# A change to a kernel

A Trainium2 kernel in raw Bass. Each change is traced through the code before it is run; then its result is given, and at the end why.

## The inputs

From the reference program:

~~~python
D_MODEL = 1024
BATCH = 1
SEQ = 4096
DEPTH = 1
DEC_BATCH = 1
DEC_SEQ = 64
PAST_LEN = 512
CHUNK = 64
GROUP_W = D_MODEL // 4
D_MIX = 4 * GROUP_W
N_SPLITS = 11
IN_COLS = N_SPLITS * GROUP_W
CONV_A_W = 3
CONV_B_W = 31
POOL_WINDOWS = (2, 4, 8, 16)
POOL_GROUPS = len(POOL_WINDOWS)
POOL_CH = GROUP_W // POOL_GROUPS
POOL_HIST = max(POOL_WINDOWS) - 1
N_MEM = 256
MEM_HEADS = 4
MEM_HEAD_DIM = GROUP_W // MEM_HEADS
EPS = 1e-6
kernel_name = 'hymba_conv_pool_memory_streaming_encoder'
_drawn_inputs = setup_inputs
def setup_inputs(seed: int = 0) -> dict:
    key = jax.random.key(seed)
    ks = jax.random.split(key, 24)
    f = jnp.float32
    nrm = lambda k, shape, scale: jax.random.normal(k, shape, f) * scale
    return {
        'x_prompt': nrm(ks[0], (BATCH, SEQ, D_MODEL), 1.0),
        'x_sample': nrm(ks[1], (DEC_BATCH, DEC_SEQ, D_MODEL), 1.0),
        'mem_prompt': nrm(ks[2], (BATCH, N_MEM, D_MODEL), 1.0),
        'state_conv_a': nrm(ks[3], (DEPTH, DEC_BATCH, CONV_A_W - 1, GROUP_W), 1.0),
        'state_conv_b': nrm(ks[4], (DEPTH, DEC_BATCH, CONV_B_W - 1, GROUP_W), 1.0),
        'state_pool': nrm(ks[5], (DEPTH, DEC_BATCH, POOL_HIST, GROUP_W), 1.0),
        'cache_mem_k': nrm(ks[6], (DEPTH, DEC_BATCH, N_MEM, MEM_HEADS, MEM_HEAD_DIM), 1.0),
        'cache_mem_v': nrm(ks[7], (DEPTH, DEC_BATCH, N_MEM, MEM_HEADS, MEM_HEAD_DIM), 1.0),
        'norm_g': 1.0 + nrm(ks[8], (DEPTH, D_MODEL), 0.05),
        'w_in': nrm(ks[9], (DEPTH, D_MODEL, IN_COLS), D_MODEL ** -0.5),
        'conv_a_w': nrm(ks[10], (DEPTH, CONV_A_W, GROUP_W), CONV_A_W ** -0.5),
        'conv_b_w': nrm(ks[11], (DEPTH, CONV_B_W, GROUP_W), CONV_B_W ** -0.5),
        'conv_b_bias': nrm(ks[12], (DEPTH, GROUP_W), 0.02),
        'ln_b_g': 1.0 + nrm(ks[13], (DEPTH, GROUP_W), 0.05),
        'ln_b_b': nrm(ks[14], (DEPTH, GROUP_W), 0.02),
        'pool_w': nrm(ks[15], (DEPTH, POOL_GROUPS, POOL_CH, POOL_CH), POOL_CH ** -0.5),
        'pool_bias': nrm(ks[16], (DEPTH, GROUP_W), 0.02),
        'pool_scale': 1.0 + nrm(ks[17], (DEPTH, GROUP_W), 0.1),
        'mem_norm_g': 1.0 + nrm(ks[18], (DEPTH, D_MODEL), 0.05),
        'w_mem_k': nrm(ks[19], (DEPTH, D_MODEL, GROUP_W), D_MODEL ** -0.5),
        'w_mem_v': nrm(ks[20], (DEPTH, D_MODEL, GROUP_W), D_MODEL ** -0.5),
        'w_out': nrm(ks[21], (DEPTH, D_MIX, D_MODEL), D_MIX ** -0.5),
        'final_norm_g': 1.0 + nrm(ks[22], (D_MODEL,), 0.05),
    }
def setup_inputs(seed=0):
    import zlib
    import numpy as np
    out = dict(_drawn_inputs(seed))
    spreads = {}
    factors = {'state_pool': 2.917,
     'conv_b_bias': 8.0,
     'ln_b_g': 5.349,
     'ln_b_b': 21.346,
     'pool_bias': 8.0,
     'state_conv_a': 2.729,
     'cache_mem_k': 3.6,
     'cache_mem_v': 2.778,
     'pool_scale': 3.488}
    for name, (base, spread) in spreads.items():
        noise = np.random.default_rng([zlib.crc32(name.encode()), seed]).standard_normal(out[name].shape)
        drawn = base * np.exp(spread * noise) if base else spread * noise
        out[name] = __import__('jax').numpy.asarray(drawn.astype(out[name].dtype))
    for name, factor in factors.items():
        out[name] = (out[name] * factor).astype(out[name].dtype)
    return out
~~~

## The kernel

This version passes the check below. Parts that the changes do not touch are left out, as marked.

~~~python
from contextlib import ExitStack
import concourse.bass as bass
from concourse import mybir
F32 = mybir.dt.float32
F32R = mybir.dt.float32r
F16 = mybir.dt.float16
BF16 = mybir.dt.bfloat16
I32 = mybir.dt.int32
ACT = mybir.ActivationFunctionType
ALU = mybir.AluOpType
AX = mybir.AxisListType
P = 128
D = 1024
KT = D // P
GW = 256
CT = GW // P
# ... lines 17 to 20 left out
CHUNKS = SEQ // N
LAST = CHUNKS - 1
TA, TB, HP = 3, 31, 15
HA, HB = TA - 1, TB - 1
HEADS, HD, NMEM = 4, 64, 256
PAIRS, MT = HEADS // 2, NMEM // P
WINDOWS = (2, 4, 8, 16)
EPS = 1e-6
HALF = 512
# ... lines 30 to 32 left out
SLOTS = ["b_a", "b_v", "x_q", "c_u", "a_c", "a_x", "a_b", "a_g", "mix", "b_g", "zf", "c_g", "x_g",
         "zb", "t0", "t1", "t2", "t3"]
# ... lines 35 to 39 left out
    FIRST += [f"w{_n + AHEAD}"] if _n + AHEAD < NG else []
FIRST += ["zb", "n0", "n1", "n2", "n3"]
NFIRST = len(FIRST)
# ... lines 43 to 49 stand in the diff
MAGIC = 0x5F3759DF
NEWTON = 3
RSQRT = 4 + 2 * NEWTON
# ... lines 53 to 56 left out
def encoder_program(nc, x_prompt, x_sample, mem_prompt, state_conv_a, state_conv_b, state_pool,
# ... lines 58 to 62 left out
    with ctx:
        def sb(name, shape, dt=F32):
            return ctx.enter_context(nc.sbuf_tensor(name, shape, dt))
        def sem(name):
# ... lines 67 to 76 stand in the diff
        y_lo = sb("y_lo", [P, KT, N], F32R)
        xb = sb("xb", [P, D])
        ob = sb("ob", [P, 2, D])
        kt_hi = sb("kt_hi", [P, PAIRS, NMEM], F32R)
        kt_lo = sb("kt_lo", [P, PAIRS, NMEM], F32R)
        v_hi = sb("v_hi", [P, MT, PAIRS, 3 * HD], F32R)
        v_lo = sb("v_lo", [P, MT, PAIRS, 3 * HD], F32R)
        probs = sb("probs", [P, 2, 2, NMEM])
        kv = probs[:, :, :, :].rearrange("p b h m -> p b (h m)")
        pt_hi = sb("pt_hi", [P, 2, MT, N], F32R)
        pt_lo = sb("pt_lo", [P, 2, MT, N], F32R)
# ... lines 88 to 93 left out
        gate = sb("gate", [P, 3, CT, N])
        dq_hi = sb("dq_hi", [P, CT, N], F32R)
        dq_lo = sb("dq_lo", [P, CT, N], F32R)
# ... lines 97 to 113 stand in the diff
        tiny = sb("tiny", [P, CT])
        w_sq = sb("w_sq", [P, FT])
        w_exp = sb("w_exp", [P, FT])
# ... lines 117 to 129 left out
        U = [ctx.enter_context(nc.psum_tensor(f"u{b}", [P, HALF], F32)) for b in range(3)]
        sps = ctx.enter_context(nc.psum_tensor("sps", [P, 2, HALF], F32))
        qps = ctx.enter_context(nc.psum_tensor("qps", [P, 2, HALF], F32))
        ops = ctx.enter_context(nc.psum_tensor("ops", [P, HALF], F32))
# ... lines 134 to 137 left out
            def at(self, i, k):
                return i * self.per + k
        def signal(name, per=1):
            return Signal(name, per)
        def needed(value):
            return type(value) is not int or value > 0
        c_in, ident_ok, consts_ok, ctr, cev, pw_in, pw_ok = (
            signal(n) for n in ("c_in", "ident_ok", "consts_ok", "ctr", "cev", "pw_in", "pw_ok"))
        ramp_s, zero_ok, gf_in = signal("ramp_s"), signal("zero_ok"), signal("gf_in")
        mt_ready = signal("mt_ready")
        first_in = [signal(f"first_in{j}") for j in range(4)]
        w_in_ok = [signal(f"w_in_ok{g}") for g in range(NG)]
        gx_in, gm_in, gsq_ok, gx_ok, tiny_ok = (signal(n) for n in ("gx_in", "gm_in", "gsq_ok", "gx_ok", "tiny_ok"))
        wsq_ok, wscl_ok, whi_ok, wlo_ok = (signal(n) for n in ("wsq_ok", "wscl_ok", "whi_ok", "wlo_ok"))
        kw_in = [signal(f"kw_in{b}") for b in range(4)]
        mn_hi, mn_lo, kw_hi, kw_lo, kvp, kv_ok, kv_in, ktp, kt_h, kt_l, v_h, v_l = (
            signal(n) for n in ("mn_hi", "mn_lo", "kw_hi", "kw_lo", "kvp", "kv_ok", "kv_in", "ktp",
                                "kt_h", "kt_l", "v_h", "v_l"))
        st_in, stp, st_ok, stored_st = (signal(n) for n in ("st_in", "stp", "st_ok", "stored_st"))
        x_in = signal("x_in", 32)
        x_sq, x_v, x_scaled = signal("x_sq", 2), signal("x_v", 2 * RSQRT), signal("x_scaled", 2)
        h_hi_ok, h_lo_ok = signal("h_hi_ok", 4), signal("h_lo_ok", 4)
        u_ready = signal("u_ready", len(SLOTS))
        s_ready, pt_ready, pv_ready, o_piece = signal("s_ready", 2), signal("pt_ready", 2), signal("pv_ready", 2), signal("o_piece", PIECES)
        hist_ok, sig_ok, glu_ok, conv_step = signal("hist_ok", 3), signal("sig_ok"), signal("glu_ok"), signal("conv_step", 2 * TB)
        bn_s, ln_v, zt_ok, zs_ok, bg_ok, yb_ok = (
            signal("bn_s", 2), signal("ln_v", RSQRT + 2 * NEWTON), signal("zt_ok"),
            signal("zs_ok"), signal("bg_ok"), signal("yb_ok"))
        ac_ok, va_ok, conv_a, ag_ok, ya_ok = signal("ac_ok"), signal("va_ok"), signal("conv_a", 4 * CT), signal("ag_ok"), signal("ya_ok")
        cu_ok, win_ok, d_ok, d_hi, d_lo, mix_ok, cg_ok, yc_ok = (
            signal("cu_ok"), signal("win_ok", 4), signal("d_ok"), signal("d_hi"), signal("d_lo"),
            signal("mix_ok"), signal("cg_ok"), signal("yc_ok"))
        q_hi, q_lo, nmax_ok, exp_ok, rcp_ok, p_ok = (
# ... lines 171 to 178 stand in the diff
            if type(i) is int and i == 0:
                n = FIRST.index(name)
                return n + 1, U[n % 3]
            k = SLOTS.index(name)
            if type(i) is int and i == CHUNKS:
                return NFIRST + len(SLOTS) * (CHUNKS - 1) - 2 + k + 1, U[(NFIRST - 2 + k) % 3]
            return (i - 1) * len(SLOTS) + NFIRST + k + 1, U[(NFIRST + k) % 3]
        EMPTIED = {"b_a": (sig_ok, 1), "b_v": (glu_ok, 1), "x_q": (q_lo, 1), "c_u": (cu_ok, 1),
                   "a_c": (ac_ok, 1), "a_x": (va_ok, 1), "a_b": (conv_a, 4 * CT), "a_g": (ag_ok, 1),
                   "mix": (mix_ok, 1), "b_g": (bg_ok, 1), "zf": (zt_ok, 1), "c_g": (cg_ok, 1),
                   "x_g": (xg_ok, 1), "zb": (zs_ok, 1)}
        EMPTIED |= {f"w{g}": (wscl_ok, 3 * g + 1) for g in range(NG)}
        def emptied(i, name):
            if type(i) is int and i == 0:
# ... lines 193 to 198 left out
            else:
                k = SLOTS.index(name)
                order = SLOTS[:-2] if type(i) is int and i == CHUNKS else SLOTS
# ... lines 202 to 213 left out
        w_out_v = w_out[0].rearrange("(k p) (h c) -> h k p c", p=P, c=HALF)
        def pos(name):
            return ORDER.index(name) * CT
# ... lines 217 to 223 stand in the diff
            return w_raw(j).rearrange("p k c -> p (k c)")
        block = ctx.enter_context(nc.Block())
        @block.sync
        def _(sp):
# ... lines 228 to 230 left out
            def load_memory_weights(k):
                if k >= 4:
                    sp.wait_ge(kw_lo.sem, k - 3)
                sp.dma_start(raw[:, k % 4, 0:GW], w_mem_k[0, k * P:(k + 1) * P, :]).then_inc(kw_in[k % 4].sem, 16)
                sp.dma_start(raw[:, k % 4, GW:2 * GW], w_mem_v[0, k * P:(k + 1) * P, :]).then_inc(kw_in[k % 4].sem, 16)
# ... lines 236 to 245 left out
            sp.dma_start(gm[:, :], mem_norm_g[0].partition_broadcast(P)).then_inc(gm_in.sem, 16)
            load_split(2)
            load_split(3)
            sp.wait_ge(u_ready.sem, FIRST.index("t1") + 1)
# ... lines 250 to 262 left out
            for k in range(4, KT):
                load_memory_weights(k)
            sp.wait_ge(kw_lo.sem, KT)
            load_split(NG - 1)
            sp.wait_ge(kv_ok.sem, 2)
            for dst, off in ((new_k, 0), (new_v, GW)):
                sp.dma_start(dst[0, 0].rearrange("(t p) h d -> p t (h d)", p=P), kv[:, :, off:off + GW]).then_inc(kv_in.sem, 16)
            def store_states(k, outs):
                sp.wait_ge(st_ok.sem, 2 * k + 2)
                (a, b, c) = outs
# ... lines 273 to 296 stand in the diff
                            sp.dma_start(kv_s[:, :, off:off + GW], src[0, 0].rearrange("(t p) h d -> p t (h d)", p=P)).then_inc(kv_in.sem, 16)
                        sp.dma_start(z[0:HB, 0, :], state_conv_b[0, 0]).then_inc(st_in.sem, 16)
                        sp.dma_start(z[0:HP, 1, :], state_pool[0, 0]).then_inc(st_in.sem, 16)
                        sp.dma_start(yc[0:HA, 1, :], state_conv_a[0, 0]).then_inc(st_in.sem, 16)
                    if q == 8 and x_next is not None:
# ... lines 302 to 307 stand in the diff
                if type(i) is int and i >= LAST:
                    store_states(i - LAST, ((new_a_p, new_b_p, new_c_p), (new_a_s, new_b_s, new_c_s))[i - LAST])
# ... lines 310 to 312 left out
            def prompt_chunk(i, here, nxt, after):
                sync_chunk(i, N, [x_prompt[0, bass.ds(h, P), :] for h in here], [y_prompt[0, bass.ds(h, P), :] for h in here],
# ... lines 315 to 320 stand in the diff
            prompt_chunk(LAST - 1, [(LAST - 1) * N, (LAST - 1) * N + P], LAST * N + P, None)
            prompt_chunk(LAST, [LAST * N, LAST * N + P], None, None)
# ... lines 323 to 328 left out
        def _(pe):
            def three(out, a_hi, a_lo, b_hi, b_lo, first, last):
                nc.tensor.matmul(out, a_hi, b_hi, start=first, stop=False)
                nc.tensor.matmul(out, a_hi, b_lo, start=False, stop=False)
                return nc.tensor.matmul(out, a_lo, b_hi, start=False, stop=last)
            def transposes(i, names, j, rows=xb):
                m = j[1]
                pe.wait_ge(x_scaled.sem, j[0] + 1)
                for h, name in enumerate(names):
# ... lines 338 to 340 left out
                    _, bank = slot(i, name)
# ... lines 342 to 344 left out
                    ins.then_inc(u_ready.sem, 1)
            def weight_sums(g):
# ... lines 347 to 349 left out
                _, bank = slot(0, f"w{g}")
                nc.tensor.matmul(bank[:, 0:CT], ones[:, :], tiny[:, :], start=True, stop=False)
                pe.wait_ge(wsq_ok.sem, CT * (g + 1))
                nc.tensor.matmul(bank[:, 0:CT], ones[:, :], w_sq[:, CT * g:CT * g + CT], start=False,
                                 stop=True).then_inc(u_ready.sem, 1)
            def project(i, n, name):
# ... lines 356 to 358 left out
                _, bank = slot(i, name)
                if name == ORDER[0]:
                    pe.wait_ge(h_lo_ok.sem, h_lo_ok.at(i, 4 if n == N else 2))
                for c in range(CT):
                    if type(i) is int and i == 0:
# ... lines 364 to 368 left out
                ins.then_inc(u_ready.sem, 1)
            def scores(i, n, p):
                nt = len(tiles(n))
                if p == 0:
                    pe.wait_ge(q_lo.sem, q_lo.at(i, 1))
                    if not (type(i) is int and i == 0):
                        pe.wait_ge(r_ok.sem, r_ok.at(i, -2))
# ... lines 376 to 385 left out
            def probs_t(i, n, p):
                nt = len(tiles(n))
                if p == 0:
                    if not (type(i) is int and i == 0):
                        pe.wait_ge(r_ok.sem, r_ok.at(i, 0))
# ... lines 391 to 399 left out
                ins.then_inc(pt_ready.sem, 1)
# ... lines 401 to 412 left out
            def mix(i, n):
# ... lines 414 to 416 left out
                _, bank = slot(i, "mix")
                pe.wait_ge(d_lo.sem, d_lo.at(i, 1))
                if type(i) is int and i == 0:
# ... lines 420 to 423 left out
                ins.then_inc(u_ready.sem, 1)
            def z_rows(i, n):
# ... lines 426 to 428 left out
                _, bank = slot(i, "zf")
                pe.wait_ge(conv_step.sem, conv_step.at(i, 2 * TB))
                for t, t0, m in tiles(n):
                    for c in range(CT):
                        ins = nc.tensor.transpose(bank[0:m, t * GW + c * P:t * GW + (c + 1) * P],
                                                  z[:, c, t0:t0 + m], ident[:, :])
                ins.then_inc(u_ready.sem, 1)
            def z_back(i, n):
                free = emptied(i, "zb")
                if free:
                    pe.wait_ge(*free)
                _, bank = slot(i, "zb")
                pe.wait_ge(zt_ok.sem, zt_ok.at(i, 1))
                for t, t0, m in tiles(n):
                    for c in range(CT):
                        ins = nc.tensor.transpose(bank[:, c * N + t0:c * N + t0 + m],
                                                  zt[0:m, t, c * P:(c + 1) * P], ident[0:m, 0:m])
                ins.then_inc(u_ready.sem, 1)
            def out_half(i, n, half, nxt=None):
                banks = sps if half == 0 else qps
                if half == 0:
                    pe.wait_ge(exp_ok.sem, exp_ok.at(i, 4 if n == N else 2))
                else:
                    pe.wait_ge(pt_lo_ok.sem, pt_lo_ok.at(i, 4))
                for a in range(KT):
# ... lines 454 to 461 stand in the diff
                    ins.then_inc(o_piece.sem, 1)
                    if half == 1 and a == 5 and type(i) is int and i == LAST:
                        keys_t(1)
                    if nxt and a == 5:
                        transposes(i, *nxt)
            def keys_t(k):
                if k == 0:
                    pe.wait_ge(kv_ok.sem, 2)
                else:
                    pe.wait_ge(kv_in.sem, 64)
                    pe.wait_ge(yx_ok.sem, yx_ok.at(LAST, 1))
                for p in range(PAIRS):
                    for t in range(MT):
                        ins = nc.tensor.transpose(ops[:, p * NMEM + t * P:p * NMEM + (t + 1) * P],
                                                  (kv, kv_s)[k][:, t, p * P:(p + 1) * P], ident[:, :])
# ... lines 477 to 484 left out
            def memory_products():
                pe.wait_ge(mn_lo.sem, 4)
                for k in range(KT):
                    pe.wait_ge(kw_lo.sem, k + 1)
                    for t in range(MT):
                        ins = three(sps[:, t, :], y_hi[:, k, t * P:(t + 1) * P], y_lo[:, k, t * P:(t + 1) * P],
                                    wo_hi[:, k % WST, :], wo_lo[:, k % WST, :], k == 0, k == KT - 1)
                    ins.then_inc(kvp.sem, 1)
            def chunk(i, n, nxt):
                first = type(i) is int and i == 0
                def prj(name):
                    project(i, n, name)
                    g = ORDER.index(name) + AHEAD
                    if first and g < NG:
                        weight_sums(g)
                project(i, n, "b_a")
                if first:
# ... lines 502 to 530 left out
                if nxt:
                    transposes(i, *nxt[0])
                out_half(i, n, 0)
                out_half(i, n, 1, nxt[1] if len(nxt) > 1 else None)
            def states_out(n):
                for src, ln, b, off in ((glu, HB, 0, 0), (cu, HP, 0, GW), (va, HA, 1, 0)):
# ... lines 537 to 550 left out
            def next_tiles(i, names=("t0", "t1", "t2", "t3")):
                return [(names[0:2], (2 * i + 4, P)), (names[2:4], (2 * i + 5, P))]
            chunk(0, N, next_tiles(0, ("n0", "n1", "n2", "n3")))
            with pe.Fori(1, LAST) as i:
                chunk(i, N, next_tiles(i))
            chunk(LAST, N, [(("t0", "t1"), (2 * LAST + 4, SAMPLE))])
            states_out(N)
            pe.wait_ge(kt_l.sem, 2)
            pe.wait_ge(st_in.sem, 48)
            for c in range(CT):
                nc.tensor.transpose(ops[:, c * P:c * P + HB], z[0:HB, 0, c * P:(c + 1) * P], ident[0:HB, 0:HB])
# ... lines 562 to 567 left out
            pe.wait_ge(r_ok.sem, r_ok.at(CHUNKS, 2))
            states_out(SAMPLE)
        @block.scalar
        def _(act):
            def at(i, name):
                n, bank = slot(i, name)
                act.wait_ge(u_ready.sem, n)
                return bank[:, :].rearrange("p (c n) -> p c n", c=CT)
# ... lines 576 to 581 left out
            def squares(j, m, i=0, rows=xb, loaded=None):
                act.wait_ge(loaded or x_in.sem, 16 if loaded else 16 * (j - 3))
                if needed(j):
                    act.wait_ge(x_v.sem, RSQRT * j)
                if needed(o_sq.at(i, 0)):
                    act.wait_ge(o_sq.sem, o_sq.at(i, 0))
                nc.scalar.activation(junk[0:m, :], rows[0:m, :], ACT.Square,
                                     accum_out=X_SQ[0:m, 0:1]).then_inc(x_sq.sem, 1)
            def rows_hi(i, names, j, t, m):
                for h, name in enumerate(names):
                    n, bank = slot(i, name)
# ... lines 593 to 603 stand in the diff
                    if j > 1:
                        act.wait_ge(wsq_ok.sem, j - 1)
                    nc.scalar.activation(junkw[:, j % 2, :], w_flat(j), ACT.Square, accum_out=w_sq[:, j:j + 1]).then_inc(wsq_ok.sem, 1)
            def w_high(g):
# ... lines 608 to 610 left out
                for j in (CT * g, CT * g + 1):
                    nc.scalar.activation(w_hi[:, j], w_raw(j), ACT.Copy, scale=w_scl[:, j:j + 1]).then_inc(whi_ok.sem, 1)
            def exps(i, n, p):
                nt = len(tiles(n))
                for t, t0, m in tiles(n):
# ... lines 616 to 618 left out
                    if s >= 2:
                        act.wait_ge(pt_ready.sem, pt_ready.at(i, (s - 2) // nt + 1))
                    elif type(i) is int and i == 0:
                        act.wait_ge(kv_in.sem, 32)
                        act.wait_ge(v_l.sem, 1)
                    else:
                        act.wait_ge(pt_ready.sem, pt_ready.at(i, 0))
                        if type(i) is int and i == CHUNKS:
# ... lines 627 to 632 left out
            def probs_hi(i, n, p):
                act.wait_ge(pt_ready.sem, pt_ready.at(i, p + 1))
                if needed(pv_ready.at(i, p)):
                    act.wait_ge(pv_ready.sem, pv_ready.at(i, p))
                for h in range(2):
                    src = qps[:, h, :].rearrange("p (k n) -> p k n", k=MT)[:, :, 0:n]
                    nc.scalar.activation(pt_hi[:, h, :, 0:n], src, ACT.Copy).then_inc(pt_hi_ok.sem, 1)
            def y_high(i, n, k, src, s):
                act.wait_ge(s.sem, s.at(i, 1))
                nc.scalar.activation(y_hi[:, k:k + CT, 0:n], src, ACT.Copy).then_inc(y_hi_ok.sem, 1)
            def keys_values_hi(k):
                act.wait_ge(ktp.sem, k + 1)
                if k == 1:
                    act.wait_ge(pv_ready.sem, pv_ready.at(LAST, 2))
                if k == 0:
                    act.wait_ge(zero_ok.sem, 3)
                nc.scalar.activation(kt_hi[:, :, :], ops[:, :].rearrange("p (a m) -> p a m", a=PAIRS), ACT.Copy,
                                     scale=HD ** -0.5).then_inc(kt_h.sem, 1)
                for t in range(MT):
                    src = (kv, kv_s)[k][:, t, GW:2 * GW].rearrange("p (a h d) -> p a h d", a=PAIRS, h=2)
                    dst = v_hi[:, t].rearrange("p a (s d) -> p a s d", s=3)[:, :, 0::2, :]
                    ins = nc.scalar.activation(dst, src, ACT.Copy)
                ins.then_inc(v_h.sem, 1)
            def states_ok(k):
                act.wait_ge(stp.sem, 2 * k + 1)
                nc.scalar.activation(ya[0:HB, 0, :], sps[0:HB, 0, 0:GW], ACT.Copy)
                nc.scalar.activation(ya[0:HP, 1, :], sps[0:HP, 0, GW:2 * GW], ACT.Copy).then_inc(st_ok.sem, 1)
                nc.scalar.activation(yc[0:HA, 0, :], sps[0:HA, 1, 0:GW], ACT.Copy).then_inc(st_ok.sem, 1)
            def memory_hi(t):
                for h in range(2):
                    src = mem_t[2 * t + h].rearrange("p (k c) -> p k c", k=4)
                    act.wait_ge(mt_ready.sem, 2 * t + h + 1)
                    nc.scalar.activation(y_hi[:, 4 * h:4 * h + 4, t * P:(t + 1) * P], src, ACT.Copy).then_inc(mn_hi.sem, 1)
            def kw(k):
                b = k % 4
                act.wait_ge(kw_in[b].sem, 32 * (k // 4 + 1))
                if needed(k - WST + 1):
                    act.wait_ge(kvp.sem, k - WST + 1)
                nc.scalar.activation(wo_hi[:, k % WST, :], raw[:, b, :], ACT.Copy).then_inc(kw_hi.sem, 1)
            def chunk(i, n, nxt):
                first = type(i) is int and i == 0
# ... lines 674 to 690 left out
                if nxt:
                    squares(nxt[0][1], nxt[0][3], i)
                scaled_out(i, n, "x_q", dq_hi[:, :, 0:n], ACT.Copy, q_hi)
                prepare(2)
                if first:
                    for k in range(4, KT):
                        kw(k)
                    act.wait_ge(pw_in.sem, 64)
                    nc.scalar.activation(pw_hi[:, :, :], ya[:, 0, :].rearrange("p (c m) -> p c m", c=CT), ACT.Copy).then_inc(pw_ok.sem, 1)
                    act.wait_ge(kvp.sem, KT)
                    nc.scalar.activation(kv[:, :, :], sps[:, :, :], ACT.Copy).then_inc(kv_ok.sem, 2)
                act.wait_ge(hist_ok.sem, hist_ok.at(i, 3))
                if needed(d_ok.at(i, 0)):
                    act.wait_ge(d_ok.sem, d_ok.at(i, 0))
                scaled_out(i, n, "c_u", cu[:, :, HP:HP + n], ACT.Copy, cu_ok)
                prepare(3)
                if first:
                    keys_values_hi(0)
                exps(i, n, 0)
                scaled_out(i, n, "a_c", gate[:, 1, :, 0:n], ACT.Copy, ac_ok)
# ... lines 711 to 714 left out
                act.wait_ge(d_ok.sem, d_ok.at(i, 1))
                act.wait_ge(s_ready.sem, s_ready.at(i, 2))
                nc.scalar.activation(dq_hi[:, :, 0:n], yc[:, :, 0:n], ACT.Copy).then_inc(d_hi.sem, 1)
# ... lines 718 to 728 left out
                act.wait_ge(glu_ok.sem, glu_ok.at(i, 1))
                scaled_out(i, n, "b_g", gate[:, 0, :, 0:n], ACT.Silu, bg_ok)
# ... lines 731 to 738 stand in the diff
                u = at(i, "zb")
                for c in range(CT):
                    ins = nc.scalar.activation(z[:, c, 0:n], u[:, c, 0:n], ACT.Silu,
                                               scale=cst[:, c, R_LNG:R_LNG + 1], bias=cst[:, c, R_LNB:R_LNB + 1])
                ins.then_inc(zs_ok.sem, 1)
# ... lines 744 to 757 stand in the diff
                    act.wait_ge(o_v.sem, o_v.at(i, 0))
                for t, _, m in tiles(n):
                    if needed(o_sq.at(i, t)):
                        act.wait_ge(o_sq.sem, o_sq.at(i, t))
                    if nxt:
                        act.wait_ge(x_sq.sem, nxt[-1][1] + 1)
                    nc.scalar.activation(junk[0:m, :], ob[0:m, t, :], ACT.Square,
                                         accum_out=O_SQ[0:m, t:t + 1]).then_inc(o_sq.sem, 1)
                if type(i) is int and i >= LAST:
                    states_ok(i - LAST)
            squares(0, P, rows=ob[:, 0], loaded=first_in[0].sem)
            act.wait_ge(gx_in.sem, 16)
            nc.scalar.activation(junkw[:, 0, :], gx[:, :], ACT.Square, accum_out=G_SQ).then_inc(gsq_ok.sem, 1)
            squares(1, P, rows=ob[:, 1], loaded=first_in[1].sem)
            act.wait_ge(gsq_ok.sem, 1)
            w_squares(0)
            rows_hi(0, ("t0", "t1"), 0, 0, P)
            w_squares(1)
            rows_hi(0, ("t2", "t3"), 1, 1, P)
            w_high(0)
            act.wait_ge(ctr.sem, 1)
            nc.scalar.activation(cst[:, :, :], ops[:, 0:CT * NR].rearrange("p (c r) -> p c r", c=CT), ACT.Copy).then_inc(cev.sem, 1)
            squares(2, P, loaded=first_in[2].sem)
            w_squares(2)
            squares(3, P, rows=ob[:, 0], loaded=first_in[3].sem)
# ... lines 783 to 787 left out
            with act.Fori(1, LAST) as i:
                chunk(i, N, next_tiles(i))
            chunk(LAST, N, [(("t0", "t1"), 2 * LAST + 4, 0, SAMPLE)])
            chunk(CHUNKS, SAMPLE, [])
        @block.vector
        def _(dve):
            def at(i, name):
                n, bank = slot(i, name)
                dve.wait_ge(u_ready.sem, n)
                return bank[:, :].rearrange("p (c n) -> p c n", c=CT)
            def rsqrt(s, i, k, sq, v, w, y, mul, add=EPS):
                if needed(s.at(i, k)):
# ... lines 800 to 815 left out
            def rows_rms(j, m):
                dve.wait_ge(x_sq.sem, j + 1)
                if needed(j):
                    dve.wait_ge(x_scaled.sem, j)
                rsqrt(x_v, 0, RSQRT * j, X_SQ[0:m, 0:1], X_V[0:m, 0:1], X_SH[0:m, 0:1], X_Y[0:m, 0:1], 1.0 / D)
            def rows_scale(j, m, gain=gx, rows=xb):
                dve.wait_ge(x_v.sem, RSQRT * (j + 1))
                nc.vector.scalar_tensor_tensor(rows[0:m, :], rows[0:m, :], X_Y[0:m, 0:1], gain[0:m, :],
                                               ALU.mult, ALU.mult).then_inc(x_scaled.sem, 1)
            def rows_lo(i, names, hi_base, t, m):
                for h, name in enumerate(names):
                    n, bank = slot(i, name)
                    dve.wait_ge(h_hi_ok.sem, hi_base + h + 1)
# ... lines 829 to 838 stand in the diff
                                        ALU.bitwise_and).then_inc(gx_ok.sem, 1)
                dve.wait_ge(gx_ok.sem, 1)
# ... lines 841 to 845 left out
            def w_scale(g):
                n, bank = slot(0, f"w{g}")
                o = slice(CT * g, CT * g + CT)
                dve.wait_ge(u_ready.sem, n)
# ... lines 850 to 856 left out
            def w_low(g):
                dve.wait_ge(wscl_ok.sem, 3 * g + 3)
                for j in (CT * g, CT * g + 1):
# ... lines 860 to 862 left out
                    nc.vector.scalar_tensor_tensor(w_lo[:, j].rearrange("p k c -> p (k c)"), w_flat(j), w_scl[:, j:j + 1],
                                                   w_hi[:, j].rearrange("p k c -> p (k c)"),
                                                   ALU.mult, ALU.subtract).then_inc(wlo_ok.sem, 1)
# ... lines 866 to 897 left out
            def probs_lo(i, n, p):
                for h in range(2):
                    dve.wait_ge(pt_hi_ok.sem, pt_hi_ok.at(i, 2 * p + h + 1))
                    src = qps[:, h, :].rearrange("p (k n) -> p k n", k=MT)[:, :, 0:n]
                    nc.vector.tensor_tensor(pt_lo[:, h, :, 0:n], src, pt_hi[:, h, :, 0:n].bitcast(F32), ALU.subtract).then_inc(pt_lo_ok.sem, 1)
            def memory_lo(t):
                for h in range(2):
# ... lines 905 to 907 left out
                    nc.vector.tensor_tensor(y_lo[o], src, y_hi[o].bitcast(F32), ALU.subtract).then_inc(mn_lo.sem, 1)
            def kw(k):
                b = k % 4
                dve.wait_ge(kw_hi.sem, k + 1)
                nc.vector.tensor_tensor(wo_lo[:, k % WST, :], raw[:, b, :],
                                        wo_hi[:, k % WST, :].bitcast(F32), ALU.subtract).then_inc(kw_lo.sem, 1)
            def chunk(i, n, nxt):
                first = type(i) is int and i == 0
# ... lines 916 to 957 left out
                if first:
# ... lines 959 to 962 left out
                    nc.vector.tensor_tensor(pw_lo[:, :, :], ya[:, 0, :].rearrange("p (c m) -> p c m", c=CT),
                                            pw_hi[:, :, :].bitcast(F32), ALU.subtract).then_inc(pw_ok.sem, 1)
# ... lines 965 to 987 left out
                ins.then_inc(d_ok.sem, 1)
# ... lines 989 to 1003 left out
                nc.vector.tensor_tensor(dq_lo[:, :, 0:n], yc[:, :, 0:n], dq_hi[:, :, 0:n].bitcast(F32), ALU.subtract).then_inc(d_lo.sem, 1)
# ... lines 1005 to 1032 left out
                if needed(zt_ok.at(i, 0)):
                    dve.wait_ge(zt_ok.sem, zt_ok.at(i, 0))
                n_zf, bank = slot(i, "zf")
                dve.wait_ge(u_ready.sem, n_zf)
                for t, _, m in tiles(n):
                    ins = nc.vector.bn_stats(bn6[0:m, t, :], bank[0:m, t * GW:(t + 1) * GW])
# ... lines 1039 to 1048 left out
                rsqrt(ln_v, i, 0, mv[0:m0, 0:nt, 1], L_V[0:m0, 0:nt], L_SH[0:m0, 0:nt], L_Y[0:m0, 0:nt], 1.0)
                dve.wait_ge(ln_v.sem, ln_v.at(i, 4 + 2 * NEWTON * nt))
                for t, _, m in tiles(n):
# ... lines 1052 to 1059 stand in the diff
                                        gate[:, 2, :, 0:n], ALU.mult).then_inc(yx_ok.sem, 1)
                dve.wait_ge(zs_ok.sem, zs_ok.at(i, 1))
                dve.wait_ge(bg_ok.sem, bg_ok.at(i, 1))
# ... lines 1063 to 1080 stand in the diff
                dve.wait_ge(o_sq.sem, o_sq.at(i, nt))
                if needed(o_ok.at(i, 0)):
                    dve.wait_ge(o_ok.sem, o_ok.at(i, 0))
                rsqrt(o_v, i, 0, O_SQ[0:m0, 0:nt], O_V[0:m0, 0:nt], O_SH[0:m0, 0:nt], O_Y[0:m0, 0:nt], 1.0 / D)
# ... lines 1085 to 1090 left out
            def add_half(i, n, half):
                banks = sps if half == 0 else qps
                dve.wait_ge(o_piece.sem, o_piece.at(i, (half + 1) * KT))
                for t, _, m in tiles(n):
                    if half == 0:
                        dve.wait_ge(res_in[t].sem, res_in[t].at(i, 16))
                    c = slice(half * HALF, (half + 1) * HALF)
                    nc.vector.tensor_tensor(ob[0:m, t, c], banks[0:m, t, :], ob[0:m, t, c], ALU.add).then_inc(r_ok.sem, 1)
            def keys_values_lo(k):
                dve.wait_ge(kt_h.sem, k + 1)
                nc.vector.scalar_tensor_tensor(kt_lo[:, :, :], ops[:, :].rearrange("p (a m) -> p a m", a=PAIRS),
                                               HD ** -0.5, kt_hi[:, :, :].bitcast(F32), ALU.mult, ALU.subtract).then_inc(kt_l.sem, 1)
                dve.wait_ge(v_h.sem, k + 1)
                for t in range(MT):
                    src = (kv, kv_s)[k][:, t, GW:2 * GW].rearrange("p (a h d) -> p a h d", a=PAIRS, h=2)
                    hi = v_hi[:, t].rearrange("p a (s d) -> p a s d", s=3)[:, :, 0::2, :]
                    lo = v_lo[:, t].rearrange("p a (s d) -> p a s d", s=3)[:, :, 0::2, :]
                    ins = nc.vector.tensor_tensor(lo, src, hi.bitcast(F32), ALU.subtract)
                ins.then_inc(v_l.sem, 1)
# ... lines 1110 to 1124 left out
            rows_rms(0, P)
            gain_scale()
            rows_scale(0, P, gx, ob[:, 0])
            rows_rms(1, P)
            rows_scale(1, P, gx, ob[:, 1])
            rows_lo(0, ("t0", "t1"), 0, 0, P)
            w_scale(0)
            rows_lo(0, ("t2", "t3"), 2, 1, P)
# ... lines 1133 to 1136 left out
            rows_rms(2, P)
            dve.wait_ge(gm_in.sem, 16)
            rows_scale(2, P, gm)
            w_low(1)
            rows_rms(3, P)
            rows_scale(3, P, gm, ob[:, 0])
# ... lines 1143 to 1146 left out
            with dve.Fori(1, LAST) as i:
                chunk(i, N, next_tiles(i))
            chunk(LAST, N, [(2 * LAST + 4, 4 * LAST + 4, SAMPLE, 0, ("t0", "t1"))])
# ... lines 1150 to 1160 left out
        def _(pool):
            def y_low(i, n, k, src, a):
                pool.wait_ge(y_hi_ok.sem, y_hi_ok.at(i, a + 1))
                nc.gpsimd.tensor_tensor(y_lo[:, k:k + CT, 0:n], src, y_hi[:, k:k + CT, 0:n].bitcast(F32),
                                        ALU.subtract).then_inc(y_lo_ok.sem, 1)
# ... lines 1166 to 1173 stand in the diff
                pool.wait_ge(win_ok.sem, win_ok.at(i, 2))
                nc.gpsimd.tensor_tensor(sa[:, 1, 6:S2 + n], sb_[:, 1, 4:S4 + n], sb_[:, 1, 0:S4 + n - 4], ALU.add).then_inc(win_ok.sem, 1)
                pool.wait_ge(win_ok.sem, win_ok.at(i, 3))
                r = slice(HD, P)
                last = nc.gpsimd.tensor_tensor(sb_[r, 1, S4:S4 + n], sa[r, 1, S2:S2 + n], sa[r, 1, S2 - 8:S2 + n - 8], ALU.add)
                if first:
                    last.then_inc(ramp_s.sem, 1)
                    pool.wait_ge(ramp_s.sem, 5)
                    nc.gpsimd.tensor_tensor(sa[0:HD, :, S2:S2 + 16], sa[0:HD, :, S2:S2 + 16], ramp[0:HD], ALU.mult)
# ... lines 1183 to 1203 left out
            with pool.Fori(1, LAST) as i:
                chunk(i, N)
            chunk(LAST, N)
# ... lines 1207 to 1210 left out
_OUTS = [(1, SEQ, D), (1, SAMPLE, D), (1, 1, HA, GW), (1, 1, HB, GW), (1, 1, HP, GW),
         (1, 1, NMEM, HEADS, HD), (1, 1, NMEM, HEADS, HD), (1, 1, HA, GW), (1, 1, HB, GW), (1, 1, HP, GW)]
# ... lines 1213 to 1227 left out
~~~

## The check

Each version is built for the chip and then run in the instruction-level simulator with its race detector on. The run must end, and the outputs must be finite and agree with the reference within bounds. A version can fail by a data race, a semaphore race, a deadlock, NaN or inf, wrong values, a read of memory that it has not written, or a refusal by the build. The simulator fills memory that was never written with NaN and refuses most reads of bytes that still belong to an earlier tile.

## Change 1, to the kernel above

~~~diff
--- before.py
+++ after.py
@@ -43,7 +43,7 @@
 Y_ORDER = [0, 4, 6, 2]
 K_ORDER = [k + c for k in Y_ORDER for c in range(CT)]
 PIECES = 2 * KT
-RAW, WST = 8, 4
+RAW, WST, RING = 4, 4, 8
 R_AW, R_BW = 0, TA
 R_BIAS, R_LNG, R_LNB, R_PB, R_PS = range(TA + TB, TA + TB + 5)
 NR = TA + TB + 5
@@ -67,10 +67,11 @@
             return ctx.enter_context(nc.semaphore(name))
         w_hl = sb("w_hl", [P, 2, FT, KT, P], F16)
         w_hi, w_lo = w_hl[:, 0], w_hl[:, 1]
-        stage = sb("stage", [P, 2, KT, P])
-        raw = stage[:, :, :, :].rearrange("p a b c -> p (a b c)").rearrange("p (s n) -> p s n", n=HALF)
-        wo_hi = sb("wo_hi", [P, WST, HALF], F32R)
-        wo_lo = sb("wo_lo", [P, WST, HALF], F32R)
+        with nc.sbuf_tensor("under_ring", [P, 8 * HALF], F32), nc.sbuf_tensor("stage", [P, 4 * HALF], F32) as stage,                 nc.sbuf_tensor("gm", [P, D], F32) as gm,                 nc.sbuf_tensor("junkw", [P, 2, D], BF16) as junkw:
+            raw = stage[:, :].rearrange("p (s n) -> p s n", n=HALF)
+        ring = sb("ring", [P, RING, 2, HALF], F32R)
+        wo_hi, wo_lo = ring[:, :, 0], ring[:, :, 1]
+        wo_split = nc.dram_tensor("wo_split", (PIECES, P, 2, HALF), F32).ap()
         h_hi = sb("h_hi", [P, KT, N], F16)
         h_lo = sb("h_lo", [P, KT, N], F16)
         y_hi = sb("y_hi", [P, KT, N], F32R)
@@ -97,17 +98,15 @@
         S2, S4 = HP - 1, HP - 3
         sa = sb("sa", [P, CT, S2 + N])
         sb_ = sb("sb4", [P, CT, S4 + N])
-        zt = sa[:, :, :].rearrange("p a b -> p (a b)")[:, 0:2 * GW].rearrange("p (t c) -> p t c", t=2)
+        zt = sb("zt", [P, 2, GW])
         junk = sb("junk", [P, D], BF16)
-        raws = [raw[:, b, :] for b in range(4)] + [kv[:, b, :] for b in range(MT)] + [
+        raws = [kv[:, b, :] for b in range(MT)] + [
             win[:, :, :].rearrange("p a b -> p (a b)")[:, 0:HALF] for win in (sb_, sa)]
         kv_s = gate[:, 0:MT, :, :].rearrange("p b c n -> p b (c n)")
         pw_hi = sb("pw_hi", [P, CT, P], F32R)
         pw_lo = sb("pw_lo", [P, CT, P], F32R)
         gf = sb("gf", [P, D])
         gx = sb("gx", [P, D])
-        gm = sb("gm", [P, D])
-        junkw = sb("junkw", [P, 2, D], BF16)
         iramp = sb("iramp", [P, CT, 16], I32)
         ident = sb("ident", [P, P])
         ones = sb("ones", [P, P])
@@ -171,8 +170,9 @@
             signal("q_hi"), signal("q_lo"), signal("nmax_ok", 2), signal("exp_ok", 4), signal("rcp_ok", 4), signal("p_ok", 4))
         pt_hi_ok, pt_lo_ok, xg_ok, yx_ok = signal("pt_hi_ok", 4), signal("pt_lo_ok", 4), signal("xg_ok"), signal("yx_ok")
         y_hi_ok, y_lo_ok = signal("y_hi_ok", 4), signal("y_lo_ok", 4)
-        raw_in = [signal(f"raw_in{b}", 16 * PIECES // RAW) for b in range(RAW)]
-        wo_hi_ok, wo_lo_ok = signal("wo_hi_ok", PIECES), signal("wo_lo_ok", PIECES)
+        raw_in = [signal(f"raw_in{b}") for b in range(RAW)]
+        wo_hi_ok, wo_lo_ok, wo_kept = signal("wo_hi_ok"), signal("wo_lo_ok"), signal("wo_kept")
+        wo_in = [signal(f"wo_in{b}", 16 * PIECES // RING) for b in range(RING)]
         res_in, stored = [signal(f"res_in{t}", 16) for t in range(2)], [signal(f"stored{t}", 16) for t in range(2)]
         r_ok, o_sq, o_v, o_ok = signal("r_ok", 4), signal("o_sq", 2), signal("o_v", RSQRT + 2 * NEWTON), signal("o_ok")
         def slot(i, name):
@@ -217,7 +217,7 @@
         def w_raw(j):
             g = j // CT + 1
             if g == NG:
-                return stage[:, j % 2]
+                return stage[:, (j % 2) * D:(j % 2 + 1) * D].rearrange("p (k c) -> p k c", c=P)
             return (w_hi, w_lo)[j % 2][:, CT * g:CT * g + CT].rearrange("p a k c -> p (a k c)").bitcast(F32).rearrange(
                 "p (k c) -> p k c", c=P)
         def w_flat(j):
@@ -273,24 +273,29 @@
                 sp.dma_start(b[0, 0], ya[0:HB, 0, :]).then_inc(stored_st.sem, 16)
                 sp.dma_start(c[0, 0], ya[0:HP, 1, :]).then_inc(stored_st.sem, 16)
                 sp.dma_start(a[0, 0], yc[0:HA, 0, :]).then_inc(stored_st.sem, 16)
+            def keep(q):
+                sp.wait_ge(wo_lo_ok.sem, q + 1)
+                sp.dma_start(wo_split[q], ring[:, q % RING].bitcast(F32)).then_inc(wo_kept.sem, 16)
             def sync_chunk(i, n, x_here, y_here, x_next, x_after):
-                if type(i) is int and i == 0:
+                first = type(i) is int and i == 0
+                if first:
                     sp.wait_ge(wlo_ok.sem, FT)
                 for t, _, m in tiles(n):
-                    if not (type(i) is int and i == 0):
+                    if not first:
                         sp.wait_ge(stored[t].sem, stored[t].at(i, 0))
                     sp.dma_start(ob[0:m, t, :], x_here[t]).then_inc(res_in[t].sem, 16)
+                if first:
+                    sp.wait_ge(pt_ready.sem, 2)
+                    sp.wait_ge(d_ok.sem, 1)
                 for q in range(PIECES):
-                    if q == 4:
-                        sp.wait_ge(pt_ready.sem, pt_ready.at(i, 2))
-                    elif q == 6:
-                        sp.wait_ge(d_ok.sem, d_ok.at(i, 1))
-                    elif q == 7:
-                        sp.wait_ge(u_ready.sem, slot(i, "zb")[0])
-                    elif q >= RAW or q < 4 and not (type(i) is int and i == 0):
-                        sp.wait_ge(wo_lo_ok.sem, wo_lo_ok.at(i, q - RAW + 1))
                     half, k = q // KT, K_ORDER[q % KT]
-                    sp.dma_start(raws[q % RAW], w_out_v[half, k]).then_inc(raw_in[q % RAW].sem, 16)
+                    if first:
+                        if q >= RAW:
+                            keep(q - RAW)
+                        sp.dma_start(raws[q % RAW], w_out_v[half, k]).then_inc(raw_in[q % RAW].sem, 16)
+                    else:
+                        sp.wait_ge(o_piece.sem, o_piece.at(i, q - RING + 1))
+                        sp.dma_start(ring[:, q % RING].bitcast(F32), wo_split[q]).then_inc(wo_in[q % RING].sem, 16)
                     if type(i) is int and i == LAST and q == KT:
                         sp.wait_ge(y_lo_ok.sem, y_lo_ok.at(LAST, 4))
                         for src, off in ((cache_mem_k, 0), (cache_mem_v, GW)):
@@ -302,6 +307,9 @@
                         v = NFIRST - 2 if type(i) is int and i == 0 else i * len(SLOTS) + NFIRST - 2
                         sp.wait_ge(u_ready.sem, v)
                         sp.dma_start(xb[:, :], x_next).then_inc(x_in.sem, 16)
+                if first:
+                    for q in range(PIECES - RAW, PIECES):
+                        keep(q)
                 if x_after is not None:
                     sp.wait_ge(u_ready.sem, i * len(SLOTS) + NFIRST)
                     sp.dma_start(xb[0:x_after.shape[0], :], x_after).then_inc(x_in.sem, 16)
@@ -315,6 +323,7 @@
                            x_prompt[0, bass.ds(nxt, P), :] if nxt is not None else None,
                            x_prompt[0, bass.ds(after, P), :] if after is not None else x_sample[0] if nxt is not None else None)
             prompt_chunk(0, [0, P], N + P, 2 * N)
+            sp.wait_ge(wo_kept.sem, 16 * PIECES)
             with sp.Fori(1, LAST - 1) as i:
                 h0, h1, nx, af = (sp.snap(i * N + t) for t in (0, P, N + P, 2 * N))
                 prompt_chunk(i, [h0, h1], nx, af)
@@ -454,8 +463,11 @@
                     q = half * KT + a
                     if half == 0 and a % CT == 0:
                         pe.wait_ge(y_lo_ok.sem, y_lo_ok.at(i, a // CT + 1))
-                    pe.wait_ge(wo_lo_ok.sem, wo_lo_ok.at(i, q + 1))
-                    k, s = K_ORDER[a], q % WST
+                    k, s = K_ORDER[a], q % RING
+                    if type(i) is int and i == 0:
+                        pe.wait_ge(wo_lo_ok.sem, q + 1)
+                    else:
+                        pe.wait_ge(wo_in[s].sem, wo_in[s].at(i - 1, 16 * (q // RING + 1)))
                     for t, t0, m in tiles(n):
                         ins = three(banks[0:m, t, :], y_hi[:, k, t0:t0 + m], y_lo[:, k, t0:t0 + m],
                                     wo_hi[:, s, :], wo_lo[:, s, :], a == 0, a == KT - 1)
@@ -593,11 +605,12 @@
                     act.wait_ge(u_ready.sem, n)
                     src = bank[:, :].rearrange("p (k c) -> p k c", k=4)[:, :, 0:m]
                     nc.scalar.activation(h_hi[:, 4 * h:4 * h + 4, t * P:t * P + m], src, ACT.Copy).then_inc(h_hi_ok.sem, 1)
-            def piece_hi(i, q):
-                act.wait_ge(raw_in[q % RAW].sem, raw_in[q % RAW].at(i, 16 * (q // RAW + 1)))
-                if needed(o_piece.at(i, q - WST + 1)):
-                    act.wait_ge(o_piece.sem, o_piece.at(i, q - WST + 1))
-                nc.scalar.activation(wo_hi[:, q % WST, :], raws[q % RAW], ACT.Copy).then_inc(wo_hi_ok.sem, 1)
+            def piece_hi(q):
+                act.wait_ge(raw_in[q % RAW].sem, 16 * (q // RAW + 1))
+                if q >= RING:
+                    act.wait_ge(o_piece.sem, q - RING + 1)
+                    act.wait_ge(wo_kept.sem, 16 * (q - RING + 1))
+                nc.scalar.activation(wo_hi[:, q % RING, :], raws[q % RAW], ACT.Copy).then_inc(wo_hi_ok.sem, 1)
             def w_squares(g):
                 act.wait_ge(w_in_ok[g].sem, 16 * CT)
                 for j in (CT * g, CT * g + 1):
@@ -731,8 +744,9 @@
                 y_high(i, n, 0, ya[:, :, 0:n], ya_ok)
                 act.wait_ge(va_ok.sem, va_ok.at(i, 1))
                 scaled_out(i, n, "c_g", gate[:, 1, :, 0:n], ACT.Silu, cg_ok)
-                for q in range(WST):
-                    piece_hi(i, q)
+                if first:
+                    for q in range(RAW):
+                        piece_hi(q)
                 scaled_out(i, n, "x_g", gate[:, 2, :, 0:n], ACT.Silu, xg_ok)
                 y_high(i, n, 4, yc[:, :, 0:n], yc_ok)
                 y_high(i, n, 6, gate[:, 2, :, 0:n], yx_ok)
@@ -744,14 +758,18 @@
                 if nxt:
                     rows_hi(i, nxt[0][0], *nxt[0][1:])
                 y_high(i, n, 2, z[:, :, 0:n], yb_ok)
-                for q in range(WST, PIECES):
-                    piece_hi(i, q)
-                    if q == KT + 1 and len(nxt) > 1:
-                        squares(nxt[1][1], nxt[1][3], i)
-                    if type(i) is int and i == LAST and q == PIECES - 1:
-                        keys_values_hi(1)
-                    if q == KT + 7 and len(nxt) > 1:
-                        rows_hi(i, nxt[1][0], *nxt[1][1:])
+                if first:
+                    for q in range(RAW, KT + 2):
+                        piece_hi(q)
+                if len(nxt) > 1:
+                    squares(nxt[1][1], nxt[1][3], i)
+                if first:
+                    for q in range(KT + 2, PIECES):
+                        piece_hi(q)
+                if type(i) is int and i == LAST:
+                    keys_values_hi(1)
+                if len(nxt) > 1:
+                    rows_hi(i, nxt[1][0], *nxt[1][1:])
                 nt = len(tiles(n))
                 act.wait_ge(r_ok.sem, r_ok.at(i, 2 * nt))
                 if needed(o_v.at(i, 0)):
@@ -829,10 +847,10 @@
                     src = bank[:, :].rearrange("p (k c) -> p k c", k=4)[:, :, 0:m]
                     o = (slice(None), slice(4 * h, 4 * h + 4), slice(t * P, t * P + m))
                     nc.vector.tensor_tensor(h_lo[o], src, h_hi[o], ALU.subtract).then_inc(h_lo_ok.sem, 1)
-            def piece_lo(i, q):
-                dve.wait_ge(wo_hi_ok.sem, wo_hi_ok.at(i, q + 1))
-                nc.vector.tensor_tensor(wo_lo[:, q % WST, :], raws[q % RAW],
-                                        wo_hi[:, q % WST, :].bitcast(F32), ALU.subtract).then_inc(wo_lo_ok.sem, 1)
+            def piece_lo(q):
+                dve.wait_ge(wo_hi_ok.sem, q + 1)
+                nc.vector.tensor_tensor(wo_lo[:, q % RING, :], raws[q % RAW],
+                                        wo_hi[:, q % RING, :].bitcast(F32), ALU.subtract).then_inc(wo_lo_ok.sem, 1)
             def gain_scale():
                 dve.wait_ge(gsq_ok.sem, 1)
                 nc.vector.tensor_scalar(G_EXP.bitcast(I32), G_SQ.bitcast(I32), 1, EXP_MASK, ALU.logical_shift_right,
@@ -1052,8 +1070,9 @@
                     ins = nc.vector.tensor_scalar(zt[0:m, t, :], bank[0:m, t * GW:(t + 1) * GW], mv[0:m, t, 0:1],
                                                   L_Y[0:m, t:t + 1], ALU.subtract, ALU.mult)
                 ins.then_inc(zt_ok.sem, 1)
-                for q in range(WST):
-                    piece_lo(i, q)
+                if first:
+                    for q in range(RAW):
+                        piece_lo(q)
                 dve.wait_ge(xg_ok.sem, xg_ok.at(i, 1))
                 dve.wait_ge(pv_ready.sem, pv_ready.at(i, 2))
                 nc.vector.tensor_tensor(gate[:, 2, :, 0:n], ops[:, :].rearrange("p (c n) -> p c n", c=CT)[:, :, 0:n],
@@ -1063,18 +1082,23 @@
                 nc.vector.tensor_tensor(z[:, :, 0:n], z[:, :, 0:n], gate[:, 0, :, 0:n], ALU.mult).then_inc(yb_ok.sem, 1)
                 if nxt:
                     rows_lo(i, nxt[0][4], nxt[0][1], 0, nxt[0][2])
-                for q in range(WST, PIECES):
-                    piece_lo(i, q)
-                    if q == KT + 2 and len(nxt) > 1:
-                        rows_rms(nxt[1][0], nxt[1][2])
-                    if q == KT + 5 and len(nxt) > 1:
-                        rows_scale(nxt[1][0], nxt[1][2])
-                    if q == KT + 3:
-                        add_half(i, n, 0)
-                    if type(i) is int and i == LAST and q == PIECES - 1:
-                        keys_values_lo(1)
-                    if q == KT + 7 and len(nxt) > 1:
-                        rows_lo(i, nxt[1][4], nxt[1][1], 1, nxt[1][2])
+                if first:
+                    for q in range(RAW, KT + 3):
+                        piece_lo(q)
+                if len(nxt) > 1:
+                    rows_rms(nxt[1][0], nxt[1][2])
+                    rows_scale(nxt[1][0], nxt[1][2])
+                if first:
+                    for q in range(KT + 3, KT + 5):
+                        piece_lo(q)
+                add_half(i, n, 0)
+                if first:
+                    for q in range(KT + 5, PIECES):
+                        piece_lo(q)
+                if type(i) is int and i == LAST:
+                    keys_values_lo(1)
+                if len(nxt) > 1:
+                    rows_lo(i, nxt[1][4], nxt[1][1], 1, nxt[1][2])
                 add_half(i, n, 1)
             def normalise(i, n):
                 nt, m0 = len(tiles(n)), min(n, P)
@@ -1166,8 +1190,6 @@
             def chunk(i, n):
                 first = type(i) is int and i == 0
                 pool.wait_ge(cu_ok.sem, cu_ok.at(i, 1))
-                if needed(zs_ok.at(i, 0)):
-                    pool.wait_ge(zs_ok.sem, zs_ok.at(i, 0))
                 nc.gpsimd.tensor_tensor(sa[:, :, 0:S2 + n], cu[:, :, 1:HP + n], cu[:, :, 0:HP + n - 1], ALU.add).then_inc(win_ok.sem, 1)
                 pool.wait_ge(win_ok.sem, win_ok.at(i, 1))
                 nc.gpsimd.tensor_tensor(sb_[:, :, 0:S4 + n], sa[:, :, 2:S2 + n], sa[:, :, 0:S2 + n - 2], ALU.add).then_inc(win_ok.sem, 1)
~~~

### Trace

1. Hunks in order.
- Constants: `RAW` 8 to 4, new `RING` = 8.
- Allocation: `under_ring`, `stage`, `gm`, `junkw` are opened in a `with` and freed; `ring` is allocated after; `wo_hi`/`wo_lo` become views of `ring`; new DRAM `wo_split`.
- `zt` gets its own tensor; `raws` becomes kv[0], kv[1], `sb_`, `sa`; old `gm`, `junkw` removed.
- Signals: `raw_in` per 1, new `wo_kept`, `wo_in[0..7]` per 32.
- `w_raw`: flat `stage` slices.
- SP: `keep(q)`; chunk 0 loads raws and stores the split; later chunks load `ring` from `wo_split`; wait `wo_kept` ≥ 256 after chunk 0.
- PE `out_half`: slot `q % RING`, waits `wo_lo_ok` or `wo_in`.
- ACT `piece_hi`, DVE `piece_lo`: chunk 0 only; tails regrouped.
- Pool: `zs_ok` wait dropped.

2. Aliasing. `ring` is 8×2×512×4 = 32768 B per partition. `under_ring` is 8×512×4 = 16384 B, `stage` 8192 B, `gm` 4096 B, `junkw` 4096 B: 32768 B in all. If the freed range is reused, slots 0–3 (4096 B each) lie on `under_ring`, slots 4–5 on `stage`, 6 on `gm`, 7 on `junkw`. `kw` writes only `k % WST`, slots 0–3, so it misses `stage`. Slot 4 is first written by `piece_hi(4)`, after `raw_in[0]` ≥ 32, issued by SP after `wlo_ok` ≥ FT, so `stage` readers are done. `gm` is last read by `rows_scale(3, ...)`, upstream of `memory_products` and so of `pt_ready`. `junkw` writes signal `wsq_ok` (the one for `gx` signals `gsq_ok`), upstream of `wlo_ok`. No read of `stage`, `gm` or `junkw` follows a `ring` write over them. Each ring half is written before it is read under that name.

3. Space. Old: stage 8192 + wo 16384 + gm 4096 + junkw 4096 = 32768 B; new: 32768 B. Growth is `zt`, 2048 B; the total cannot be formed from the printed lines.

4. `raws` in chunk 0. SP waits `pt_ready` ≥ 2 (probs read) and `d_ok` ≥ 1 (`sa`, `sb_` read), then loads q = 0–3. Load q = 4 follows `keep(0)`, which waits `wo_lo_ok` ≥ 1: `piece_lo(0)` finished, and it waited `wo_hi_ok` ≥ 1. q = 15 follows `keep(11)`, `wo_lo_ok` ≥ 12; raw 3 was last read by piece 11. Closed. Each `raw_in[b]` has one DMA in flight. Chunk 1 reuses `sa` after `cu_ok`, signalled by ACT after it waited `r_ok` ≥ 4, downstream of all pieces.

5. `zt` no longer overlaps `sa`, so the Pool wait on `zs_ok` guards nothing there. Its write follows `u_ready` for "zf" of the same chunk; the earlier `z_back` precedes that on PE, whose matmuls complete in program order according to the Trainium skill, PSUM — Partial Sum Buffer.

6. Deadlock in chunk 0? ACT order: `piece_hi(4..9)`, `squares`, `piece_hi(10..15)`, `rows_hi`. `piece_hi(8)` needs `raw_in[0]` ≥ 48 (after `keep(4)`, `wo_lo_ok` ≥ 5), `o_piece` ≥ 1, `wo_kept` ≥ 16: all upstream. SP at q = 8 waits `u_ready` ≥ NFIRST−2 (n0, n1 transposes, before `out_half` 0), loads `xb`; `squares` then runs. PE transposes n2, n3 after q = 13, needing `rows_scale`, placed after `piece_lo(10)`. Half 1 writes `qps`, not held by `add_half(0)`. `piece_hi(15)` needs `o_piece` ≥ 8 and load 15 (`wo_lo_ok` ≥ 12). No cycle.

7. Later chunks. Chunk 1, q = 0: wait `o_piece` ≥ 16−7 = 9, the last read of slot 0 (q = 8 of chunk 0). q = 8: 17. q = 15: 24. `keep` reads of `ring` are covered by `wo_kept` ≥ 256, the full count. PE waits `wo_in[s].at(0, 16)` = 16 and 32; chunk 2 waits 48, 64. One DMA per slot in flight, since the second waits on `o_piece`. At LAST, the cache load at q = 8 waits `y_lo_ok`, needed by `keys_t(1)` at q = 13; SP reaches it after `o_piece.at(LAST, 1)`. No cycle. DMAs use `.bitcast(F32)` on the `ring` side and `wo_split` is F32, so no cast is asked of SP.

8. `wo_kept`: can a partial count be met by the wrong DMA? All 16 `keep` stores increment one semaphore. ACT waits `16 * (q - RING + 1)`: 16 at q = 8, 32 at q = 9, up to 128 at q = 15, then overwrites slot q−8.
SP order: L0–L3, keep0, L4, keep1, L5, keep2, L6, keep3, L7, keep4, L8. No SP wait on `wo_kept` lies between them; each `keep` waits only `wo_lo_ok`. On DVE, `piece_lo(0..3)` run back to back, so keep0–keep3 are issued within a short span and are in flight together.
`piece_hi(8)` waits `raw_in[0]` ≥ 48, so L8 and therefore keep0–keep4 have been issued: 80 increments possible, wait value 16. q = 12: keep0–keep8 issued, 144 possible, wait 80. q = 15: keep0–keep11, 192 possible, wait 128.
The Trainium skill, DMA: Bandwidth & Descriptors, states that with two DMAs in flight on one semaphore a wait can pass before the earlier one has landed, because the later one's engines fill the count; it asks for one semaphore per in-flight slot. So 16 can be made from keep1–keep4 while keep0 still reads slot 0.

9. Does another line close it? `o_piece` ≥ 1 orders only PE's read of slot 0. `raw_in[0]` ≥ 48 is L8's completion, on the same queue after keep0. The same page says that within one queue of one engine a completed later descriptor implies the earlier has finished reading, and both copies span 128 partitions. That may protect the data on the chip. The unchanged shared semaphores, by contrast, wait at full counts: `kv_in` 32 and 64, `st_in` 48, `kw_in` 32 per pair. Nothing orders keep1's issue after keep0's completion or after ACT's wait.

10. Weighing. Counts in steps 4, 6 and 7 close, and the aliasing is ordered. The build risks (2048 B growth, handles used after their `with`) are not shown to fail. The one open fault is `act.wait_ge(wo_kept.sem, 16 * (q - RING + 1))` at q = 8 of chunk 0, structural on every schedule: five unordered stores feed a wait for 16. Its consequence, `piece_hi(8)` writing slot 0 against keep0's read, would come after the wait and ranks second. The forecast is a semaphore race on `wo_kept`.

Verdict before the run: it fails with a semaphore race (chance of passing: 17 in 100).

### Result

The version failed with a data race.

~~~text
PsumBankConflict: PSUM bank conflict (core 0): PE WRITE(sps) and the earlier DVE READ(sps) both use PSUM bank 3, partitions 0-31, and nothing orders them: the earlier instruction is DVE instruction #2915 and engine PE is only synchronized with DVE instructions through #2912.
Prior Instruction I-5884 : DVE TensorTensor wait:S[res_in0]>=256 out=[dt.float32@ob_set:[[2048, 128], [1, 512]]] in=[dt.float32@sps_set:[[1024, 128], [1, 512]], dt.float32@ob_set:[[2048, 128], [1, 512]]] op=AluOpType.add  update:S[r_ok]++1
Current Instruction I-2967 :  PE Matmult out=[dt.float32@sps_set:[[1024, 30], [1, 128]]] in=[dt.float32@ident_set:[[128, 128], [1, 128]], dt.float32@glu_set+256:[[572, 128], [1, 30]]] start_tensor_calc=True stop_tensor_calc=True is_transpose=True tile_size=(128, 32) tile_position=(0, 0) 
~~~

## Trying a fix

The message sets a PE transpose of `glu` into `sps` (`states_out(N)`) against DVE #2915, the `sps` read in `add_half`; its `res_in0` ≥ 256 is 16·LAST + 16 with LAST = 15. PE knows DVE only through #2912, likely the `yb_ok` multiply, two `rows_lo` writes earlier. Before the change, DVE ran `add_half(i, n, 0)` after `piece_lo` 11, so PE's wait for pieces 12 to 15 covered it. PE's new `wo_in` wait from chunk 1 on follows no DVE read. A repair must order both tiles of half 0 before `states_out(N)`: `r_ok.at(LAST, 2)`, 62. `scores` already waits `r_ok.at(i, -2)`, `probs_t` `r_ok.at(i, 0)`, and `states_out(SAMPLE)` `r_ok.at(CHUNKS, 2)`; only this call lacks one, so the wait belongs there.

~~~diff
--- before.py
+++ after.py
@@ -567,4 +567,5 @@
                 chunk(i, N, next_tiles(i))
             chunk(LAST, N, [(("t0", "t1"), (2 * LAST + 4, SAMPLE))])
+            pe.wait_ge(r_ok.sem, r_ok.at(LAST, 2))
             states_out(N)
             pe.wait_ge(kt_l.sem, 2)
~~~

`r_ok` reaches 62 only when both tile reads of `sps` in LAST are done, and both banks are then free. No cycle: DVE gets there after `o_piece` of half 0, which PE has already signalled. Half 1 raises the count later on the same engine. Space is unchanged. What remains is a hidden fault in the sample chunk or its left-out state code, and the partial counts on `wo_kept`; the likelier outcome is a pass. Chance of passing: 77 in 100.

The patched version passed the check.

The run confirms the missing order before `states_out(N)`; the patched version was not run on a chip. The patch cures it. "follows no DVE read" is false: `wo_in` follows `o_piece`, itself after older DVE reads. "only this call lacks one" is too wide: `out_half` writes `sps` after `exp_ok`. The reading of #2912, marked `likely`, agrees with the printed lines: in chunk LAST only the two `rows_lo` writes stand between the `yb_ok` multiply and the first add of half 0. The check reports no other place.

## Why change 1 failed

The Trainium skill, PSUM — Partial Sum Buffer, decides it, and the message agrees: two engines must not access one bank × quadrant at once, so a semaphore has to order them. Before the change, PE's `wo_lo_ok` waits supplied that order as a side effect.

A chip is exposed too: an overlap raises `PSUM_COLLISION` with wrong reads, and a late add would sum state data into `ob`. Whether the timing allows it: not run.

The trace in hindsight. No step visited `states_out(N)`. Step 7 noted "PE waits `wo_in[s].at(0, 16)` = 16 and 32" and tested the new wait only for `ring`, as if the removed `wo_lo_ok` wait had guarded nothing else. `states_ok` shows that `states_out` fills `sps`, and the wait before `states_out(SAMPLE)` has no counterpart before `states_out(N)`. That contrast was printed, although most of the body of `states_out` is left out.

The counts of steps 7 and 8 hold (9, 17, 24; 80/16, 144/80, 192/128). Step 10 is false in calling the `wo_kept` wait "the one open fault" and in forecasting a stop there: the run went on to chunk 15. The patched version keeps the partial `wo_kept` waits unchanged and passes, so the check does not object to them. The count alone does not prove that a given store has finished, as the Trainium skill, DMA: Bandwidth & Descriptors, warns. What can protect slot 0 is step 9's point: within one ring, load 8's write comes after keep0's read, and ACT waits for that load's full count. This rests on both copies spreading alike over the engines; it was not run on a chip.

To carry over. When a change removes or replaces a wait, list what the old producer had issued before the increments it waited for, such as PSUM reads. Then check every later access that conflicts with those and relied on the wait, including the one-off code after the last chunk.
